# A change to a kernel

A Trainium2 kernel in Tile. Each change is traced through the code before it is run; then its result is given, and at the end why.

## The inputs

From the reference program:

~~~python
D_MODEL = 2048
BATCH = 1
SEQ = 256
DEPTH = 1
DEC_BATCH = 8
DEC_SEQ = 4
PAST_LEN = 1024
PAGE_SIZE = 128
MIX_DIM = D_MODEL
CONV_DIM = MIX_DIM // 2
ATTN_DIM = MIX_DIM - CONV_DIM
HEAD_DIM = 128
N_HEADS = ATTN_DIM // HEAD_DIM
CONV_W = 3
D_FF = 256 * ((8 * D_MODEL // 3 + 255) // 256)
PLE_DIM = 256
Q_BLOCK = 128
N_IN = 3 * CONV_DIM + 3 * ATTN_DIM + N_HEADS
EPS = 1e-6
SCALE = HEAD_DIM ** -0.5
kernel_name = "hymba_fox_shortconv_macaron_step"
_drawn_inputs = setup_inputs
def setup_inputs(seed: int = 0) -> dict:
    key = jax.random.key(seed)
    ks = jax.random.split(key, 32)
    n_pages = PAST_LEN // PAGE_SIZE
    n_used = DEC_BATCH * n_pages
    n_pool = n_used + max(1, n_used // 4)
    nrm = jax.random.normal
    f32 = jnp.float32
    page_table = jax.random.permutation(ks[0], n_pool)[:n_used].reshape(DEC_BATCH, n_pages).astype(jnp.int32)
    def gain(k, n):
        return 1.0 + 0.05 * nrm(k, (DEPTH, n), f32)
    return {
        "x_prompt": nrm(ks[1], (BATCH, SEQ, D_MODEL), f32),
        "x_sample": nrm(ks[2], (DEC_BATCH, DEC_SEQ, D_MODEL), f32),
        "p_prompt": nrm(ks[3], (DEPTH, BATCH, SEQ, PLE_DIM), f32),
        "p_sample": nrm(ks[4], (DEPTH, DEC_BATCH, DEC_SEQ, PLE_DIM), f32),
        "cache_k": nrm(ks[5], (DEPTH, n_pool, PAGE_SIZE, N_HEADS, HEAD_DIM), f32),
        "cache_v": nrm(ks[6], (DEPTH, n_pool, PAGE_SIZE, N_HEADS, HEAD_DIM), f32),
        "cache_logf": jax.nn.log_sigmoid(2.0 + nrm(ks[7], (DEPTH, n_pool, PAGE_SIZE, N_HEADS), f32)),
        "state_conv": nrm(ks[8], (DEPTH, DEC_BATCH, CONV_W - 1, CONV_DIM), f32),
        "page_table": page_table,
        "norm_ffn1": gain(ks[9], D_MODEL),
        "w_ffn1_gate": nrm(ks[10], (DEPTH, D_MODEL, D_FF), f32) * D_MODEL ** -0.5,
        "w_ffn1_up": nrm(ks[11], (DEPTH, D_MODEL, D_FF), f32) * D_MODEL ** -0.5,
        "w_ffn1_down": nrm(ks[12], (DEPTH, D_FF, D_MODEL), f32) * D_FF ** -0.5,
        "norm_mix": gain(ks[13], D_MODEL),
        "w_in": nrm(ks[14], (DEPTH, D_MODEL, N_IN), f32) * D_MODEL ** -0.5,
        "b_f": 2.0 + 0.5 * nrm(ks[15], (DEPTH, N_HEADS), f32),
        "conv_w": nrm(ks[16], (DEPTH, CONV_W, CONV_DIM), f32) * CONV_W ** -0.5,
        "norm_conv_out": gain(ks[17], CONV_DIM),
        "norm_attn_out": gain(ks[18], ATTN_DIM),
        "w_out": nrm(ks[19], (DEPTH, MIX_DIM, D_MODEL), f32) * MIX_DIM ** -0.5,
        "norm_ffn2": gain(ks[20], D_MODEL),
        "w_ffn2_gate": nrm(ks[21], (DEPTH, D_MODEL, D_FF), f32) * D_MODEL ** -0.5,
        "w_ffn2_up": nrm(ks[22], (DEPTH, D_MODEL, D_FF), f32) * D_MODEL ** -0.5,
        "w_ffn2_down": nrm(ks[23], (DEPTH, D_FF, D_MODEL), f32) * D_FF ** -0.5,
        "norm_ple": gain(ks[24], D_MODEL),
        "w_ple_gate": nrm(ks[25], (DEPTH, D_MODEL, D_MODEL), f32) * D_MODEL ** -0.5,
        "w_ple_proj": nrm(ks[26], (DEPTH, PLE_DIM, D_MODEL), f32) * PLE_DIM ** -0.5,
        "norm_final": 1.0 + 0.05 * nrm(ks[27], (D_MODEL,), f32),
    }
def setup_inputs(seed=0):
    import zlib
    import numpy as np
    out = dict(_drawn_inputs(seed))
    spreads = {}
    factors = {'norm_ffn2': 4.126, 'norm_ple': 8.0}
    for name, (base, spread) in spreads.items():
        noise = np.random.default_rng([zlib.crc32(name.encode()), seed]).standard_normal(out[name].shape)
        drawn = base * np.exp(spread * noise) if base else spread * noise
        out[name] = __import__('jax').numpy.asarray(drawn.astype(out[name].dtype))
    for name, factor in factors.items():
        out[name] = (out[name] * factor).astype(out[name].dtype)
    return out
~~~

## The kernel

This version passes the check below. Parts that the changes do not touch are left out, as marked.

~~~python
from contextlib import ExitStack
import numpy as np
import concourse.bass as bass
import concourse.tile as tile
from concourse import mybir
F32 = mybir.dt.float32
F32R = mybir.dt.float32r
I32 = mybir.dt.int32
AF = mybir.ActivationFunctionType
ALU = mybir.AluOpType
AX = mybir.AxisListType
PSUM = bass.MemoryType.PSUM
DRAM = bass.MemoryType.DRAM
P = 128
D = 2048
KT = D // P
SEQ = 256
DB = 8
DT = 4
NS = DB * DT
NT = SEQ + NS
DFF = 5632
NH = 8
CB = 8
PAGES = 8
PLE = 256
EPS = 1e-6
SCALE = P ** -0.5
NEG = -1e30
UE = 2 + SEQ + DB * 6
# ... lines 31 to 36 stand in the diff
    b, h, t = rows // 32, rows % 32 // 4, rows % 4
    parts = []
    def put(name, a):
        a = np.asarray(a, np.float32)
        full = np.zeros((P, a.shape[1]), np.float32)
        full[: a.shape[0]] = a
        at = sum(x.shape[1] for x in parts)
        CONST_COLS[name] = (a.shape[0], at, at + a.shape[1])
# ... lines 45 to 47 left out
    put("meancol", np.full((P, 1), 1.0 / D))
# ... lines 49 to 57 left out
    pb, pg = np.arange(64) // PAGES, np.arange(64) % PAGES
# ... lines 59 to 62 left out
def build(nc, tc, ctx, A, O):
    def pool(name, bufs=1, to=ctx, **k):
        return to.enter_context(tc.tile_pool(name=name, bufs=bufs, reuse_waits="tile", **k))
    v, s, g, pe, sy = nc.vector, nc.scalar, nc.gpsimd, nc.tensor, nc.sync
    cst = pool("cst")
    xp = pool("xp")
    rawp = pool("rawp", RAW)
    wsp = pool("wsp", HALVES)
    drp = pool("drp", space=DRAM)
    ps = pool("ps", 1, space=PSUM)
# ... lines 73 to 85 stand in the diff
    def const(name):
        r, a, b = CONST_COLS[name]
        return C[:r, a:b]
    ident = const("ident")
    gT = cst.tile([P, 120], F32, name="gT")
    G = {}
    def load_gains(names, at, eng):
        rows = sum(A[n].shape[0] for n in names) // P
        t = W["xs" if at == 0 else "f1"][0].tile([rows, P], F32, name=f"gn{at}", bufs=1)
        r = 0
        for name in names:
            n = A[name].shape[0] // P
            d = eng.dma_start(t[r:r + n, :], A[name].rearrange("(k p) -> k p", p=P))
            if eng is sy:
                tc.keep_in_program_order(d)
            G[name] = at + r
            r += n
        return t, at
# ... lines 104 to 108 left out
    def gain(name, k):
        a = G[name] + k
        return gT[:, a:a + 1]
# ... lines 112 to 116 left out
    def small_loads():
        for to, src in ((bf, A["b_f"].rearrange("(h o) -> h o", o=1)),
                        (wf, A["w_in"][:, 6144:6152].rearrange("(k p) c -> p k c", p=P)),
                        (pidx, A["page_table"].rearrange("b (g o) -> (b g) o", o=1)),
                        (ptb, A["page_table"].rearrange("b g -> (b g)").partition_broadcast(P))):
            tc.keep_in_program_order(sy.dma_start(to, src))
        v.tensor_scalar(idx, ptb, float(P), const("iota"), ALU.mult, ALU.add)
    rs = cst.tile([P, NT], F32, name="rs")
    acc = cst.tile([P, NT], F32, name="acc")
    acc2 = cst.tile([P, NT], F32, name="acc2")
    ones = const("ones")
    diag = cst.tile([P, NT], F32, name="diag")
    n0, n1, n2 = (cst.tile([P, 3], F32, name=f"n{i}") for i in range(3))
    v.memset(n0, 1.0)
    def inv_rms(squares, width):
        m = ktbank()
        for j in range(2):
            pe.matmul(m[:, j:j + 1], squares[:, j * P:j * P + P], const("meancol"), start=True, stop=True)
        pe.matmul(m[:NS, 2:3], squares[:, SEQ:], const("meancol"), start=True, stop=True)
        v.tensor_scalar(n0[:, 0:2], m[:, 0:2], float(D // width), EPS, ALU.mult, ALU.add)
        v.tensor_scalar(n0[:NS, 2:3], m[:NS, 2:3], float(D // width), EPS, ALU.mult, ALU.add)
        s.activation(n1, n0, AF.Sqrt)
        v.reciprocal(n2, n1)
        v.scalar_tensor_tensor(n1, n2, -0.5, n0, ALU.mult, ALU.mult)
# ... lines 141 to 150 stand in the diff
        for j, n in enumerate((P, P, NS)):
            c = slice(j * P, j * P + n)
            v.tensor_scalar(diag[:n, c], ident[:n, :n], r[:n, j:j + 1], None, ALU.mult)
            pe.matmul(b[:, c], ones[:n, :P], diag[:n, c], start=True, stop=True)
        v.tensor_copy(out, b[:, :NT])
    def split(hi, lo, x, gcol):
        s.activation(hi, x, AF.Copy, scale=gcol)
        v.scalar_tensor_tensor(lo, x, gcol, hi.bitcast(F32), ALU.mult, ALU.subtract)
    X = {}
    def new_x():
        X["hi"] = xp.tile([P, KT, NT], F32R, name="xh", tag="xh")
        X["lo"] = xp.tile([P, KT, NT], F32R, name="xl", tag="xl")
# ... lines 163 to 175 stand in the diff
    def load_upto(n):
        while state["loaded"] < min(n, len(items)):
            it = items[state["loaded"]]
            if it["kind"] == "w":
                t = rawp.tile([P, it["nk"], 256], F32, name="wraw", tag="raw")
                d = sy.dma_start(t, it["src"].rearrange("(k p) c -> p k c", p=P))
                if state["used"] < 24:
                    tc.keep_in_program_order(d)
            else:
                t = rawp.tile([P, NH * P], F32, name="page", tag="raw")
                g.indirect_dma_start(out=t, out_offset=None, in_=it["src"],
# ... lines 187 to 190 left out
    def split_upto(n):
        while state["split"] < min(n, len(halves)):
# ... lines 193 to 198 left out
            s.activation(hi, x, AF.Copy)
            v.tensor_tensor(lo, x, hi.bitcast(F32), ALU.subtract)
            it["parts"][j] = (hi, lo)
            state["split"] += 1
    def weight(src, k0, nk, c0):
# ... lines 204 to 210 stand in the diff
        for ci, ks in enumerate(chunks):
# ... lines 212 to 218 stand in the diff
                for b in range(2):
                    o = st["ps"][b][:, :NT]
                    for j, k in enumerate(ks):
                        hi, lo = it["parts"][j // 2 * 2]
                        w = slice(b * P, b * P + P)
                        xh, xl = act(k_of(k))
                        f = ci == 0 and j == 0
                        l = last and j == len(ks) - 1
                        pe.matmul(o, hi[:, j % 2, w], xh, start=f, stop=False)
                        pe.matmul(o, hi[:, j % 2, w], xl, start=False, stop=False)
                        pe.matmul(o, lo[:, j % 2, w], xh, start=False, stop=l)
# ... lines 230 to 236 stand in the diff
            out.append(([it], fn))
        return out
    def run_steps():
        for its, _ in steps:
            items.extend(its)
            for it in its:
                if it["kind"] == "w":
                    halves.extend((it, j) for j in range(0, it["nk"], 2))
        for its, fn in steps:
# ... lines 246 to 248 left out
    def do(fn):
        steps.append(([], fn))
    deferred = []
    def defer(fn, chunks=1):
        deferred.append((state["chunk"] + chunks, fn))
    def run_deferred(force=False):
        due = [d for d in deferred if force or d[0] <= state["chunk"]]
        for d in due:
            deferred.remove(d)
        for _, fn in due:
# ... lines 259 to 265 stand in the diff
        for gi, grp in enumerate(groups):
            def start():
                H["hi"] = work().tile([P, 8, NT], F32R, name="hh", tag="hh", bufs=2)
                H["lo"] = work().tile([P, 8, NT], F32R, name="hl", tag="hl", bufs=2)
            do(start)
            for pi, pr in enumerate(grp):
                sg = {}
                def gate(b, o, sg=sg):
                    w = work()
                    t = w.tile([P, NT], F32, name="tg", tag="tg", bufs=2)
                    v.tensor_tensor(t, o, rs, ALU.mult)
                    u = w.tile([P, NT], F32, name="sg", tag="sg", bufs=2)
                    s.activation(u, t, AF.Silu)
                    r = w.tile([P, NT], F32, name="sr", tag="sr", bufs=3)
                    g.tensor_tensor(r, u, rs, ALU.mult)
                    sg[b] = r
                def up(b, o, sg=sg, pi=pi):
                    t = work().tile([P, NT], F32, name="hd", tag="hd", bufs=2)
                    v.tensor_tensor(t, o, sg[b], ALU.mult)
# ... lines 285 to 291 stand in the diff
            lastg = gi == len(groups) - 1
            for ob in range(KT // 2):
                def down(b, o, ob=ob, lastg=lastg):
                    k = 2 * ob + b
                    v.scalar_tensor_tensor(h[:, k, :], o, 0.5, h[:, k, :], ALU.mult, ALU.add)
                    if lastg:
                        if k == 0:
                            new_x()
# ... lines 300 to 306 stand in the diff
        W[name] = (pool(name, to=st, side=side), st)
    def closed(name):
        W.pop(name)[1].close()
    def x_load(c):
        xs = W["xs"][0]
        cs = slice(c * 256, c * 256 + 256)
        xa = xs.tile([P, 2, 256], F32, name="xa", tag="xa", bufs=8)
        xb = xs.tile([NS, 256], F32, name="xb", tag="xb", bufs=8)
        tc.keep_in_program_order(sy.dma_start(xa, A["x_prompt"][:, cs].rearrange("(j p) c -> p j c", p=P)))
        tc.keep_in_program_order(sy.dma_start(xb, A["x_sample"][:, cs]))
        return xa, xb
    def x_turn(k):
        xa, xb = xin[k // 2]
        w = slice(k % 2 * P, k % 2 * P + P)
# ... lines 321 to 325 left out
        split(X["hi"][:, k, :], X["lo"][:, k, :], h[:, k, :], gain("norm_ffn1", k))
    def x_squares(c):
        for k in range(4 * c, 4 * c + 4):
            squares(k, W["xs"][0])
# ... lines 330 to 336 stand in the diff
            x_turn(k)
    def first(i, c):
        run = steps[i][1]
        def fn():
            if c == 0:
                turns(0)
# ... lines 343 to 348 stand in the diff
            if c < 3:
                x_squares(c)
        steps[i] = (steps[i][0], fn)
    for c in range(4):
        first(2 + c, c)
    def later_loads():
        t = load_gains(["norm_mix", "norm_ffn2", "norm_ple", "norm_final", "norm_conv_out", "norm_attn_out", "conv_w"], 16, sy)
        small_loads()
        defer(lambda: turn_gains(*t), 20)
    steps.insert(14, ([], lambda: closed("xs")))
    steps.insert(60, ([], later_loads))
    warm = cst.tile([P, 1], F32, name="warm")
    v.memset(warm, 1.0)
    s.activation(warm, warm, AF.Sqrt)
    a, b = CONST_COLS["ident"][1:]
    s.dma_start(C[:, a:b], A["consts"][:, a:b])
    g1 = load_gains(["norm_ffn1"], 0, s)
    for its, _ in steps[2:6]:
# ... lines 367 to 375 left out
    M = {}
    q, k_, za, zc = [None] * NH, [None] * NH, [None] * NH, [None] * CB
    def ttile(i, dt, name):
        return W["tq"][0].tile([P, NT], dt, name=name, tag=f"t{i}")
# ... lines 380 to 407 left out
        s.activation(e, a, AF.Exp, scale=-1.0)
# ... lines 409 to 422 left out
    def f_past():
# ... lines 424 to 485 left out
    def qk_evac(dst, base, scale, name):
        def fn(i):
            def evac(b, o):
                hh = 2 * i + b
                t = ttile(base + hh, F32, name)
                if scale is None:
                    v.tensor_tensor(t, o, rs, ALU.mult)
                else:
                    v.scalar_tensor_tensor(t, o, scale, rs, ALU.mult, ALU.mult)
                dst[hh] = t
            return evac
        return fn
    def natural(dst_prompt, dst_sample, src):
        t = ktbank()
        pe.transpose(t[:, 0:P], src[:, 0:P], ident)
        pe.transpose(t[:, P:2 * P], src[:, P:2 * P], ident)
        pe.transpose(t[:NS, 2 * P:3 * P], src[:, SEQ:], ident)
        v.tensor_copy(dst_prompt, t[:, :2 * P].rearrange("p (j c) -> p j c", c=P))
        v.tensor_copy(dst_sample, t[:NS, 2 * P:3 * P])
    def k_out(i):
        kp = W["kp"][0]
        kn = kp.tile([P, 2, 256], F32, name="kn", tag="kn", bufs=2)
        ks = kp.tile([NS, 256], F32, name="kns", tag="kns", bufs=2)
        for b in range(2):
            natural(kn[:, :, b * P:b * P + P], ks[:, b * P:b * P + P], k_[2 * i + b])
        c = slice(i * 256, i * 256 + 256)
        g.dma_start(O["k_prompt"][:, c].rearrange("(j p) c -> p j c", p=P), kn)
        g.dma_start(O["k_sample"][:, c], ks)
# ... lines 514 to 520 stand in the diff
                natural(M["vn"][:, :, c], M["vs"][:, c], t)
                if b == 1:
                    c = slice(i * 256, i * 256 + 256)
                    g.dma_start(O["v_prompt"][:, c].rearrange("(j p) c -> p j c", p=P), M["vn"][:, :, c])
                    g.dma_start(O["v_sample"][:, c], M["vs"][:, c])
            defer(out)
        return evac
    def qpad(gi):
        M.setdefault("qp", {})
        for b in range(4):
            t = W["tq"][0].tile([P, NH, 32], F32, name=f"qp{gi}{b}", tag=f"t{24 + 4 * gi + b}")
            g.memset(t, 0.0)
            M["qp"][gi, b] = t
        for hh in range(NH):
# ... lines 535 to 537 left out
    def wide(slot, name):
        return W["mix"][0].tile([P, 9 * P], F32, name=name, tag=f"wide{slot}")
    def fb_load(gi):
        t = wide("ac"[gi], f"Fb{gi}")
        g.dma_start(t[:, :PAGES * P], bass.AP(tensor=FS.tensor, offset=FS.offset + gi * 4 * NH * PAGES * P,
                                              ap=[[PAGES * P, 32], [0, 4], [1, PAGES * P]]))
        M["Fb", gi] = t
        M["s", gi] = wide("ba"[gi], f"s{gi}")[:, :PAGES * P + NS]
# ... lines 546 to 552 stand in the diff
                for b in range(4):
                    pe.transpose(t[:, b * P:b * P + P], its[b]["tile"][:, hh * P:hh * P + P], ident)
                kT = W["kp"][0].tile([P, 512], F32, name="kT", tag="kT", bufs=4)
                if hh % 2:
                    v.tensor_copy(kT, t)
                else:
                    s.activation(kT, t, AF.Copy)
                kTs[hh] = kT
            def score(hh):
                for b in range(4):
                    pe.matmul(sc[32 * b:32 * b + 32, :P], M["qp"][gi, b][:, hh, :], kTs[hh][:, b * P:b * P + P],
# ... lines 564 to 575 left out
    def new_scores(gi):
        sc = ktbank()
        for hh in range(NH):
# ... lines 579 to 582 left out
    def softmax(gi):
        mx = W["mix"][0]
        x = M["s", gi]
        nm = mx.tile([P, 1], F32, name=f"nm{gi}")
        sm = mx.tile([P, 1], F32, name=f"sm{gi}")
        v.tensor_reduce(nm, x, AX.X, ALU.max, negate=True)
        s.activation(x, x, AF.Exp, bias=nm, accum_out=sm)
        ri = mx.tile([P, 1], F32, name=f"ri{gi}")
        v.reciprocal(ri, sm)
        M["hm", gi] = mx.tile([P, NH], F32, name=f"hm{gi}")
        v.tensor_scalar(M["hm", gi], const("headmask"), ri, None, ALU.mult)
    def probs_t(gi):
        pt = wide("cb"[gi], f"PT{gi}")
        x = M["s", gi]
        for j in range(2):
            t = ktbank()
            for i in range(4):
                c = (4 * j + i) * P
                pe.transpose(t[:, i * P:i * P + P], x[:, c:c + P], ident)
            v.tensor_copy(pt[:, j * 512:j * 512 + 512], t)
        t = ktbank()
        pe.transpose(t[:NS, :P], x[:, PAGES * P:], ident)
        v.tensor_copy(pt[:NS, 8 * P:], t[:NS, :P])
        M["PT", gi] = pt
    def v_round(gi, r):
# ... lines 608 to 614 stand in the diff
                              its[b]["tile"][:, e * 512:e * 512 + 512], start=r == 0, stop=False, tile_position=(0, 32 * b))
            if r == PAGES - 1:
                sample_out(gi)
        return (its, fn)
    def sample_out(gi):
        mx = W["mix"][0]
        for e in range(2):
            for b in range(4):
                pe.matmul(M["va", gi][e][32 * b:32 * b + 32, :], M["PT", gi][:NS, 8 * P + 32 * b:8 * P + 32 * b + 32],
                          M["vs"][:, e * 512:e * 512 + 512], start=False, stop=True, tile_position=(0, 32 * b))
        o = mx.tile([P, P], F32, name="so", tag="so", bufs=2)
        for hh in range(NH):
            src = M["va", gi][hh // 4][:, hh % 4 * P:hh % 4 * P + P]
            m = M["hm", gi][:, hh:hh + 1]
            if hh == 0:
                v.tensor_scalar(o, src, m, None, ALU.mult)
# ... lines 631 to 633 left out
    def sample_turn(gi, o):
# ... lines 635 to 639 left out
        if gi == 1:
            for hh in range(NH):
                split(za[hh][0][:, SEQ:], za[hh][1][:, SEQ:], M["oS"][:, hh, :], gain("norm_attn_out", hh))
            sq = mx.tile([P, NH, NS], F32, name="sqS")
            s.activation(sq, M["oS"], AF.Square)
            v.tensor_reduce(acc[:, SEQ:], sq.rearrange("p h n -> p n h"), AX.X, ALU.add)
    def prompt_head(hh):
        w = W["vp"][0]
        bk = w.tile([P, SEQ], F32, name="bk", tag="bk", bufs=2)
        g.dma_start(bk, FP[hh, :].partition_broadcast(P))
        m = w.tile([P, 2, P], F32, name="pm", tag="pm", bufs=1)
        g.tensor_tensor(m[:, 0, :], const("tri"), bk[:, 0:P], ALU.subtract)
        g.tensor_tensor(m[:, 1, :], const("tri"), bk[:, P:], ALU.subtract)
# ... lines 653 to 658 stand in the diff
    def prompt_soft(hh, bk, m, sp, x):
        w = W["vp"][0]
        f0, f1 = M["nat"][:, 16 + hh:17 + hh], M["nat"][:, 24 + hh:25 + hh]
        v.scalar_tensor_tensor(x[:, 0:P], sp[:, 0:P], f0, m[:, 0, :], ALU.add, ALU.add)
        v.scalar_tensor_tensor(x[:, P:2 * P], sp[:, P:2 * P], f1, bk[:, 0:P], ALU.add, ALU.subtract)
        v.scalar_tensor_tensor(x[:, 2 * P:], sp[:, 2 * P:3 * P], f1, m[:, 1, :], ALU.add, ALU.add)
        st = w.tile([P, 6], F32, name="pst", tag="pst", bufs=2)
        for j, c in enumerate((slice(0, P), slice(P, 3 * P))):
            v.tensor_reduce(st[:, j:j + 1], x[:, c], AX.X, ALU.max, negate=True)
            s.activation(x[:, c], x[:, c], AF.Exp, bias=st[:, j:j + 1], accum_out=st[:, 2 + j:3 + j])
        v.reciprocal(st[:, 4:6], st[:, 2:4])
        for j, c in enumerate((slice(0, P), slice(P, 3 * P))):
            v.tensor_scalar(x[:, c], x[:, c], st[:, 4 + j:5 + j], None, ALU.mult)
    def prompt_turn(hh, x):
        w = W["vp"][0]
# ... lines 674 to 676 left out
        pT = w.tile([P, 3 * P], F32, name="pT", tag="pT", bufs=1)
        s.activation(pT, t[:, :3 * P], AF.Copy)
        defer(lambda: prompt_values(hh, pT))
    def prompt_values(hh, pT):
        w = W["vp"][0]
        o = ktbank()
# ... lines 683 to 689 stand in the diff
        else:
            sq = w.tile([P, NT], F32, name="sq", tag="sq", bufs=2)
            s.activation(sq[:, :SEQ], o[:, :SEQ], AF.Square)
            g.tensor_tensor(acc[:, :SEQ], acc[:, :SEQ], sq[:, :SEQ], ALU.add)
    def state_in():
        t = W["fp"][0].tile([16, CB * P], F32, name="stn")
        g.dma_start(t, A["state_conv"])
        b = ktbank()
        for i in range(CB):
            pe.transpose(b[:, 16 * i:16 * i + 16], t[:, i * P:i * P + P], ident[:16, :16])
        M["st"] = cst.tile([P, CB, DB, 2], F32, name="st")
        v.tensor_copy(M["st"].rearrange("p i b t -> p (i b t)"), b[:, :CB * 16])
    def conv_pair(i):
        u = {}
        def cevac(b, o):
            t = W["vp"][0].tile([P, NT], F32, name="tC", tag="tC", bufs=2)
            v.tensor_tensor(t, o, rs, ALU.mult)
# ... lines 707 to 714 left out
            g.tensor_copy(us[:, :, 0:2], M["st"][:, i8])
# ... lines 716 to 738 left out
        def bevac(b, o):
            w = W["vp"][0]
            i8 = 2 * i + b
            t = w.tile([P, NT], F32, name="tB", tag="tB", bufs=3)
# ... lines 743 to 753 left out
            else:
                sq = w.tile([P, NT], F32, name="sq", tag="sq", bufs=2)
                s.activation(sq, t, AF.Square)
                e.tensor_tensor(acc2, acc2, sq, ALU.add)
        ks = list(range(KT))
# ... lines 759 to 764 left out
    def kv_start():
        closed("fp")
        opened("mix")
        mx = W["mix"][0]
# ... lines 769 to 771 left out
        opened("kp")
# ... lines 773 to 775 left out
    def between(fill, marks):
        for i, f in enumerate(fill + [None]):
            for m in marks.get(i, []):
                steps.append(m if isinstance(m, tuple) else ([], m))
            if f is not None:
                steps.append(f)
    ks = list(range(KT))
    win = A["w_in"]
    do(mix_start)
# ... lines 785 to 806 stand in the diff
        at(4 * i + 4, lambda i=i: defer(lambda: k_out(i)))
    at(13, lambda: fb_load(1))
# ... lines 809 to 852 stand in the diff
    do(mix_end)
    ffn(A["w_ffn2_gate"], A["w_ffn2_up"], A["w_ffn2_down"], "norm_ple", lambda: W["f2"][0])
    E = {}
    def ple_start():
        closed("f2")
        opened("pl")
        w = W["pl"][0]
        pa = w.tile([P, 2, PLE], F32, name="pa")
        pb = w.tile([NS, PLE], F32, name="pb")
        g.dma_start(pa, A["p_prompt"].rearrange("(j p) c -> p j c", p=P))
        g.dma_start(pb, A["p_sample"])
        E["hi"] = w.tile([P, 2, NT], F32R, name="ph")
        E["lo"] = w.tile([P, 2, NT], F32R, name="plo")
        for k in range(2):
            t = ktbank()
            c = slice(k * P, k * P + P)
# ... lines 869 to 871 left out
            s.activation(E["hi"][:, k, :], t[:, :NT], AF.Copy)
            v.tensor_tensor(E["lo"][:, k, :], t[:, :NT], E["hi"][:, k, :].bitcast(F32), ALU.subtract)
        E["yn"] = w.tile([P, 2, D], F32, name="yn")
        E["ys"] = w.tile([NS, D], F32, name="ys")
    def ple_pair(i):
        sg = {}
        def gate(b, o):
            w = W["pl"][0]
            t = w.tile([P, NT], F32, name="tg", tag="tg", bufs=2)
# ... lines 881 to 915 stand in the diff
        run_steps()
_INS = {
    "x_prompt": (SEQ, D), "x_sample": (NS, D), "p_prompt": (SEQ, PLE), "p_sample": (NS, PLE),
    "cache_k": (-1, NH * P), "cache_v": (-1, NH * P), "cache_logf": (-1, P * NH), "state_conv": (DB * 2, CB * P),
    "page_table": (DB, PAGES), "norm_ffn1": (D,), "w_ffn1_gate": (D, DFF), "w_ffn1_up": (D, DFF),
    "w_ffn1_down": (DFF, D), "norm_mix": (D,), "w_in": (D, 6152), "b_f": (NH,), "conv_w": (3 * CB * P,),
    "norm_conv_out": (CB * P,), "norm_attn_out": (NH * P,), "w_out": (D, D), "norm_ffn2": (D,),
    "w_ffn2_gate": (D, DFF), "w_ffn2_up": (D, DFF), "w_ffn2_down": (DFF, D), "norm_ple": (D,),
    "w_ple_gate": (D, D), "w_ple_proj": (PLE, D), "norm_final": (D,),
}
_OUTS = [
    ("y_prompt", (SEQ, D), (1, SEQ, D)), ("y_sample", (NS, D), (DB, DT, D)),
    ("k_prompt", (SEQ, NH * P), (1, 1, SEQ, NH, P)), ("v_prompt", (SEQ, NH * P), (1, 1, SEQ, NH, P)),
    ("logf_prompt", (SEQ, NH), (1, 1, SEQ, NH)), ("conv_prompt", (2, CB * P), (1, 1, 2, CB * P)),
    ("k_sample", (NS, NH * P), (1, DB, DT, NH, P)), ("v_sample", (NS, NH * P), (1, DB, DT, NH, P)),
    ("logf_sample", (NS, NH), (1, DB, DT, NH)), ("conv_sample", (DB * 2, CB * P), (1, DB, 2, CB * P)),
]
def kernel(**inputs):
# ... lines 934 to 938 left out
    arrays, A, O = {}, {}, {}
    host = {n: np.ascontiguousarray(np.asarray(inputs[n]).reshape(shape)) for n, shape in _INS.items()}
    host["consts"] = constants()
    for name, a in host.items():
        arrays[f"in_{name}_dram"] = a
        A[name] = nc.dram_tensor(f"in_{name}_dram", a.shape, _mybir.dt.from_np(a.dtype), kind="ExternalInput").ap()
    for i, (name, shape, _) in enumerate(_OUTS):
        O[name] = nc.dram_tensor(f"out_{i}_dram", shape, F32, kind="ExternalOutput").ap()
# ... lines 947 to 950 left out
~~~

## The check

Each version is built for the chip and then run in the instruction-level simulator with its race detector on. The run must end, and the outputs must be finite and agree with the reference within bounds. A version can fail by a data race, a semaphore race, a deadlock, NaN or inf, wrong values, a read of memory that it has not written, or a refusal by the build. The simulator fills memory that was never written with NaN and refuses most reads of bytes that still belong to an earlier tile. Tile gives a tile its slot at its first write; tiles of one tag take their slots in the order in which the code first writes them, while other ready work may be reordered; a deadlock over slots is found when the kernel is built.

## Change 1, to the kernel above

~~~diff
--- before.py
+++ after.py
@@ -31,6 +31,8 @@
 RAW = 8
 HALVES = 5
 MANUAL = False
+BANKS = dict(mm=3, kt=2, sc=1, va=2)
+VSTEP = 8
 CONST_COLS = {}
 def constants():
     rows = np.arange(P)
@@ -73,13 +75,13 @@
     def bank(tag, bufs):
         return ps.tile([P, 512], F32, name=tag, tag=tag, bufs=bufs)
     def mmbank():
-        return bank("mm", 3)
-    spare = {"tags": [("kt", 2), ("va", 2)], "at": 0}
+        return bank("mm", BANKS["mm"])
+    spare = {"tags": ("kt", "sc", "mm"), "at": 0}
     def ktbank():
-        names = [n for n, c in spare["tags"] for _ in range(c)]
+        names = [n for n in spare["tags"] for _ in range(BANKS[n])]
         spare["at"] += 1
         n = names[spare["at"] % len(names)]
-        return bank(n, dict(spare["tags"])[n])
+        return bank(n, BANKS[n])
     cols = A["consts"].shape[1]
     C = cst.tile([P, cols], F32, name="consts")
     h = cst.tile([P, KT, NT], F32, name="h")
@@ -141,10 +143,10 @@
         v.tensor_tensor(n1, n1, n2, ALU.mult)
         v.scalar_tensor_tensor(n2, n1, 1.5, n2, ALU.add, ALU.mult)
         return n2
-    def norm_scale(out, squares, width, chunks):
+    def norm_scale(out, squares, width, chunks, more=2):
         def sums():
             r = inv_rms(squares, width)
-            defer(lambda: spread(out, r))
+            defer(lambda: spread(out, r), more)
         defer(sums, chunks)
     def spread(out, r):
         b = ktbank()
@@ -163,13 +165,13 @@
     def make_x(k, gname, work):
         split(X["hi"][:, k, :], X["lo"][:, k, :], h[:, k, :], gain(gname, k))
         squares(k, work)
-    def squares(k, work):
+    def squares(k, work, last_on_v=2):
         if k == 0:
             s.activation(acc, h[:, k, :], AF.Square)
         else:
             sq = work.tile([P, NT], F32, name="sq", tag="sq", bufs=2)
             s.activation(sq, h[:, k, :], AF.Square)
-            (v if k >= KT - 2 else g).tensor_tensor(acc, acc, sq, ALU.add)
+            (v if k >= KT - last_on_v else g).tensor_tensor(acc, acc, sq, ALU.add)
     steps = []
     items = []
     state = dict(loaded=0, split=0, used=0, halves_used=0, chunk=0)
@@ -204,7 +206,7 @@
         return dict(kind="w", src=src[k0 * P:(k0 + nk) * P, c0:c0 + 256], nk=nk, parts={})
     def page(src, j):
         return dict(kind="p", src=src, j=j)
-    def pair(src, c0, kts, act, evac, k_of=lambda k: k, late=False):
+    def pair(src, c0, kts, act, evac, k_of=lambda k: k, late=0, tag="mm"):
         st = {}
         out = []
         chunks = [kts[i:i + 4] for i in range(0, len(kts), 4)]
@@ -212,7 +214,7 @@
             it = weight(src, ks[0], len(ks), c0)
             def fn(ci=ci, ks=ks, it=it):
                 if ci == 0:
-                    st["ps"] = [mmbank(), mmbank()]
+                    st["ps"] = [bank(tag, BANKS[tag]) for _ in range(2)]
                 last = ci == len(chunks) - 1
                 split_upto(state["halves_used"] + HALVES)
                 state["chunk"] += 1
@@ -230,7 +232,7 @@
                     if b == 0:
                         run_deferred()
                     if last and late:
-                        defer(lambda b=b, o=o: evac(b, o))
+                        defer(lambda b=b, o=o: evac(b, o), late)
                     elif last:
                         evac(b, o)
                 state["halves_used"] += len(ks) // 2
@@ -259,7 +261,7 @@
             fn()
     def xact(k):
         return X["hi"][:, k, :], X["lo"][:, k, :]
-    def ffn(wg, wu, wd, nextgain, work, first=False):
+    def ffn(wg, wu, wd, nextgain, work):
         npairs = DFF // 256
         groups = [range(0, 3), range(3, 6)] + [range(p, p + 4) for p in range(6, npairs, 4)]
         H = {}
@@ -285,7 +287,7 @@
                     k = 2 * pi + b
                     s.activation(H["hi"][:, k, :], t, AF.Copy)
                     v.tensor_tensor(H["lo"][:, k, :], t, H["hi"][:, k, :].bitcast(F32), ALU.subtract)
-                steps.extend(pair(wg, pr * 256, list(range(KT)), xact, gate, late=first and pr == 0))
+                steps.extend(pair(wg, pr * 256, list(range(KT)), xact, gate, **(dict(late=2, tag="va") if pr == 0 else {})))
                 steps.extend(pair(wu, pr * 256, list(range(KT)), xact, up))
             k0 = grp[0] * 2
             nb = 2 * len(grp)
@@ -300,7 +302,7 @@
                         make_x(k, nextgain, work())
                 steps.extend(pair(wd, ob * 256, list(range(k0, k0 + nb)),
                                   lambda k: (H["hi"][:, k, :], H["lo"][:, k, :]), down, k_of=lambda k, k0=k0: k - k0))
-        do(lambda: norm_scale(rs, acc, D, 2))
+        do(lambda: norm_scale(rs, acc, D, 3))
     W = {}
     def opened(name, side="left"):
         st = ExitStack()
@@ -330,7 +332,7 @@
     new_x()
     opened("xs", "right")
     do(lambda: opened("f1"))
-    ffn(A["w_ffn1_gate"], A["w_ffn1_up"], A["w_ffn1_down"], "norm_mix", lambda: W["f1"][0], True)
+    ffn(A["w_ffn1_gate"], A["w_ffn1_up"], A["w_ffn1_down"], "norm_mix", lambda: W["f1"][0])
     do(lambda: closed("f1"))
     def turns(c):
         for k in range(4 * c, 4 * c + 4):
@@ -343,6 +345,7 @@
             if c < 3:
                 defer(lambda: turns(c + 1), 1)
             if c == 3:
+                spare["tags"] = ("kt", "sc")
                 x_squares(3)
                 norm_scale(rs, acc, D, 1)
             run()
@@ -514,7 +517,7 @@
     def v_evac(i):
         def evac(b, o):
             hh = 2 * i + b
-            t = W["kp"][0].tile([P, NT], F32, name="vt", tag="vt", bufs=2)
+            t = W["mix"][0].tile([P, NT], F32, name="vt", tag="vt", bufs=2)
             v.tensor_tensor(t, o, rs, ALU.mult)
             def out():
                 c = slice(hh * P, hh * P + P)
@@ -546,7 +549,7 @@
     def k_round(gi, r):
         its = [page(A["cache_k"], (4 * gi + b) * PAGES + r) for b in range(4)]
         def fn():
-            sc = bank("sc", 1)
+            sc = bank("sc", BANKS["sc"])
             kTs = {}
             def turn(hh):
                 t = ktbank()
@@ -608,7 +611,7 @@
         its = [page(A["cache_v"], (4 * gi + b) * PAGES + r) for b in range(4)]
         def fn():
             if r == 0:
-                M["va", gi] = [bank("va", 2), bank("va", 2)]
+                M["va", gi] = [bank("va", BANKS["va"]), bank("va", BANKS["va"])]
             for e in range(2):
                 for b in range(4):
                     pe.matmul(M["va", gi][e][32 * b:32 * b + 32, :], M["PT", gi][:, r * P + 32 * b:r * P + 32 * b + 32],
@@ -653,6 +656,7 @@
         sp = ktbank()
         pe.matmul(sp[:, 0:P], q[hh][:, 0:P], k_[hh][:, 0:P], start=True, stop=True)
         pe.matmul(sp[:, P:3 * P], q[hh][:, P:SEQ], k_[hh][:, 0:SEQ], start=True, stop=True)
+        za[hh] = (ttile(hh, F32R, f"zah{hh}"), ttile(8 + hh, F32R, f"zal{hh}"))
         x = w.tile([P, 3 * P], F32, name="px", tag="px", bufs=2)
         defer(lambda: prompt_soft(hh, bk, m, sp, x), 0)
         defer(lambda: prompt_turn(hh, x), 3)
@@ -683,7 +687,6 @@
         c = slice(hh * P, hh * P + P)
         pe.matmul(o[:, :SEQ], M["vn"][:, 0, c], pT[:, :SEQ], start=True, stop=False)
         pe.matmul(o[:, P:SEQ], M["vn"][:, 1, c], pT[:, SEQ:], start=False, stop=True)
-        za[hh] = (ttile(hh, F32R, f"zah{hh}"), ttile(8 + hh, F32R, f"zal{hh}"))
         split(za[hh][0][:, :SEQ], za[hh][1][:, :SEQ], o[:, :SEQ], gain("norm_attn_out", hh))
         if hh == 0:
             s.activation(acc[:, :SEQ], o[:, :SEQ], AF.Square)
@@ -785,22 +788,45 @@
     qe = qk_evac(q, 0, SCALE, "q")
     ke = qk_evac(k_, 8, None, "k")
     for i in range(4):
-        steps.extend(pair(win, 3072 + i * 256, ks, xact, qe(i)))
+        steps.extend(pair(win, 3072 + i * 256, ks, xact, qe(i), **(dict(late=2, tag="va") if i == 0 else {})))
         if i == 0:
+            do(f_past)
+        if i == 1:
             do(fgate)
-            do(f_past)
             do(state_in)
     do(lambda: run_deferred(True))
+    do(lambda: spare.update(tags=("kt", "va")))
     do(kv_start)
     fill, marks = [], {}
     def at(i, *fns):
         marks.setdefault(i, []).extend(fns)
+    rsc = cst.tile([P, NT], F32, name="rsc")
+    def out_conv(ob):
+        def evac(b, o):
+            k = 2 * ob + b
+            t = W["vp"][0].tile([P, NT], F32, name="tB", tag="tB", bufs=3)
+            v.tensor_tensor(t, o, rsc, ALU.mult)
+            g.tensor_tensor(h[:, k, :], h[:, k, :], t, ALU.add)
+        return evac
+    def out_attn(ob):
+        def evac(b, o):
+            k = 2 * ob + b
+            w = W["vp"][0]
+            t = w.tile([P, NT], F32, name="tB", tag="tB", bufs=3)
+            v.tensor_tensor(t, o, rs, ALU.mult)
+            v.tensor_tensor(h[:, k, :], h[:, k, :], t, ALU.add)
+            if k == 0:
+                new_x()
+            make_x(k, "norm_ffn2", w)
+        return evac
     for i in range(4):
         fill += pair(win, 4096 + i * 256, ks, xact, ke(i))
     for i in range(4):
         fill += pair(win, 5120 + i * 256, ks, xact, v_evac(i))
     for i in range(CB // 2):
         fill += conv_pair(i)
+    for ob in range(KT // 2):
+        fill += pair(A["w_out"], ob * 256, list(range(8)), lambda k: zc[k], out_conv(ob), late=1 if ob == 0 else 0)
     for r in range(PAGES):
         at(1 + 3 * r // 2, k_round(0, r))
     for i in range(4):
@@ -809,44 +835,20 @@
     for r in range(PAGES):
         at(13 + 3 * r // 2, k_round(1, r))
     at(17, lambda: new_scores(0), lambda: new_scores(1), lambda: softmax(0))
-    at(26, lambda: softmax(1), lambda: spare.update(tags=[("kt", 2), ("sc", 1)]), lambda: probs_t(0))
+    at(26, lambda: softmax(1), lambda: spare.update(tags=("kt", "sc")), lambda: probs_t(0))
+    at(33, lambda: closed("kp"), lambda: opened("vp"))
     at(30, lambda: probs_t(1))
     for r in range(2 * PAGES):
-        at(27 + 7 * r // 2 - r // 8, v_round(r // PAGES, r % PAGES))
-    at(33, lambda: closed("kp"), lambda: opened("vp"))
+        at(27 + VSTEP * r // 2, v_round(r // PAGES, r % PAGES))
     for hh in range(NH):
-        at(35 + 5 * hh, lambda hh=hh: prompt_head(hh))
+        at(36 + 6 * hh, lambda hh=hh: prompt_head(hh))
+    at(80, lambda: norm_scale(rsc, acc2, CB * P, 2, 1))
+    at(93, lambda: norm_scale(rs, acc, CB * P, 1))
     between(fill, marks)
-    rsa = cst.tile([P, NT], F32, name="rsa")
-    do(lambda: run_deferred(True))
-    do(lambda: spare.update(tags=[("kt", 2), ("va", 2)]))
-    do(lambda: norm_scale(rs, acc2, CB * P, 2))
-    def out_conv(ob):
-        def evac(b, o):
-            k = 2 * ob + b
-            t = W["vp"][0].tile([P, NT], F32, name="tB", tag="tB", bufs=3)
-            v.tensor_tensor(t, o, rs, ALU.mult)
-            g.tensor_tensor(h[:, k, :], h[:, k, :], t, ALU.add)
-        return evac
-    def out_attn(ob):
-        def evac(b, o):
-            k = 2 * ob + b
-            w = W["vp"][0]
-            t = w.tile([P, NT], F32, name="tB", tag="tB", bufs=3)
-            v.tensor_tensor(t, o, rsa, ALU.mult)
-            v.tensor_tensor(h[:, k, :], h[:, k, :], t, ALU.add)
-            if k == 0:
-                new_x()
-            make_x(k, "norm_ffn2", w)
-        return evac
-    for ob in range(KT // 2):
-        steps.extend(pair(A["w_out"], ob * 256, list(range(8)), lambda k: zc[k], out_conv(ob), late=ob == 0))
-        if ob == 0:
-            do(lambda: norm_scale(rsa, acc, CB * P, 3))
     for ob in range(KT // 2):
         steps.extend(pair(A["w_out"], ob * 256, list(range(8, 16)), lambda k: za[k - 8], out_attn(ob)))
     def mix_end():
-        norm_scale(rs, acc, D, 2)
+        norm_scale(rs, acc, D, 3)
         for n in ("vp", "mix", "tq"):
             closed(n)
         opened("f2")
@@ -881,35 +883,44 @@
             v.tensor_tensor(t, o, rs, ALU.mult)
             u = w.tile([P, NT], F32, name="sg", tag="sg", bufs=3)
             s.activation(u, t, AF.Sigmoid)
+            if i == KT // 2 - 1 and b == 1:
+                tc.keep_in_program_order(s.activation(warm, warm, AF.Sqrt))
             sg[b] = u
         def proj(b, o):
             k = 2 * i + b
             w = W["pl"][0]
             v.tensor_tensor(sg[b], o, sg[b], ALU.mult)
             v.tensor_tensor(h[:, k, :], h[:, k, :], sg[b], ALU.add)
-            y = w.tile([P, NT], F32, name="yt", tag="yt", bufs=3)
-            s.activation(y, h[:, k, :], AF.Copy, scale=gain("norm_final", k))
-            squares(k, w)
-            if k == KT - 1:
-                s.activation(warm, warm, AF.Sqrt)
+            y = w.tile([P, NT], F32, name="yt", tag="yt", bufs=4)
+            if k < KT - 2:
+                s.activation(y, h[:, k, :], AF.Copy, scale=gain("norm_final", k))
+                squares(k, w)
+            else:
+                squares(k, w, 1)
+                v.tensor_scalar(y, h[:, k, :], gain("norm_final", k), None, ALU.mult)
             c = slice(k * P, k * P + P)
-            defer(lambda: natural(E["yn"][:, :, c], E["ys"][:, c], y))
-        return (pair(A["w_ple_gate"], i * 256, ks, xact, gate)
+            defer(lambda: natural(E["yn"][:, :, c], E["ys"][:, c], y), 2)
+        return (pair(A["w_ple_gate"], i * 256, ks, xact, gate, **(dict(late=1, tag="va") if i == 0 else {}))
                 + pair(A["w_ple_proj"], i * 256, [0, 1], lambda k: (E["hi"][:, k, :], E["lo"][:, k, :]), proj))
     do(ple_start)
     for i in range(KT // 2):
         steps.extend(ple_pair(i))
     def finish():
         w = W["pl"][0]
+        r = inv_rms(acc, D)
         run_deferred(True)
-        r = inv_rms(acc, D)
         yp = O["y_prompt"].rearrange("(j p) c -> p j c", p=P)
-        for c in (slice(0, D // 2), slice(D // 2, D)):
+        for i in range(4):
+            c = slice(i * 512, i * 512 + 512)
             v.tensor_scalar(E["yn"][:, 0, c], E["yn"][:, 0, c], r[:, 0:1], None, ALU.mult)
-            s.activation(E["yn"][:, 1, c], E["yn"][:, 1, c], AF.Copy, scale=r[:, 1:2])
+            if i % 2:
+                s.activation(E["yn"][:, 1, c], E["yn"][:, 1, c], AF.Copy, scale=r[:, 1:2])
+            else:
+                v.tensor_scalar(E["yn"][:, 1, c], E["yn"][:, 1, c], r[:, 1:2], None, ALU.mult)
+                c2 = slice(i * 512, i * 512 + 1024)
+                s.activation(E["ys"][:, c2], E["ys"][:, c2], AF.Copy, scale=r[:NS, 2:3])
             sy.dma_start(yp[:, :, c], E["yn"][:, :, c])
-        g.tensor_scalar(E["ys"], E["ys"], r[:NS, 2:3], None, ALU.mult)
-        sy.dma_start(O["y_sample"], E["ys"])
+        s.dma_start(O["y_sample"], E["ys"])
         closed("pl")
     do(finish)
     with (tc.manual_schedule(engines={mybir.EngineType.PE}) if MANUAL else ExitStack()):
~~~

### Trace

**Step 1. The hunks in order.**
- `BANKS` (mm 3, kt 2, sc 1, va 2) and `VSTEP = 8` are added.
- `mmbank` and `ktbank` take counts from `BANKS`. The first spare tags become kt, sc, mm.
- `norm_scale` gets `more=2`, the distance from sums to spread. `squares` gets `last_on_v`.
- `pair` gets a numeric `late` and a `tag`. Its two banks come from that tag.
- `ffn`: pair 0's gate uses va with `late=2`. The closing norm has chunks 3.
- `first`, c == 3: spare tags become kt, sc.
- `vt` moves from pool kp to mix. The sc and va counts are named.
- The `za` tile calls move from `prompt_values` to `prompt_head`.
- q pair 0 uses va with `late=2`. `f_past` now precedes `fgate`, which comes after pair 1. Spare is kt, va before `kv_start`.
- `out_conv` joins `fill`, with `rsc`. The norms become marks 80 and 93. V rounds and prompt heads are respaced.
- `mix_end` norm has chunks 3.
- Final part: a warm Sqrt after the last Sigmoid, `yt` bufs 4, naturals deferred by 2, gate 0 on va with `late=1`, and output scaling in four pieces.

**Step 2. PSUM space.** 3 + 2 + 1 + 2 = 8 banks of 2 KiB. The Trainium skill gives eight banks per partition, and `[P, 512]` F32 is one bank. The total is exactly full, and each tag always uses the same count.

**Step 3. Start of ffn1: is `rs` written before the gate reads it?** With c == 3, `norm_scale(rs, acc, D, 1)` runs at chunk 3, so sums is due at 4. `run()` sets chunk 4, and after b = 0 `run_deferred()` calls sums, which appends spread, due 6. Only then does `defer(lambda b=b, o=o: evac(b, o), late)` append gate b = 0 and b = 1, due 6. `due` keeps list order, so spread is emitted first. The up pair covers chunks 5 to 8, so `sg[b]` exists at 8. Banks: the gate holds both va slots, and spare no longer names va. Spare could hit mm only before chunk 4; the up pair takes mm at chunk 5, after the turns of chunks 0 to 3. Nothing is held across.

**Step 4. ffn2 and q pair 0.** With the norm made at chunk c, sums comes at c+3 and spread at c+5. Gate or q pair 0 ends at c+4 and is due at c+6, so the value is there. q pair 1 evacuates at c+8 and `fgate` follows that, so a read of `rs` in it sees the new scale. At its old place, c+4, it would have read the old one.

**Step 5. Does `f_past` need anything from `fgate`?** The bodies of both are mostly left out. The printed lines show no read of a `fgate` product in `f_past`, so the swap cannot be judged further. After `fgate` eight chunks remain before `run_deferred(True)` and `closed("fp")`, enough for short chains of deferrals.

**Step 6. ple gate 0.** Sums at c+3, spread due c+5. The gate's last chunk is c+4, so its evacuations are due c+5, behind spread. The proj pair has one chunk, c+5: matmuls of b = 0, then `run_deferred()` (spread, gate 0, gate 1), then `evac(0, o)` reading `sg[0]`. The order holds by one position. `squares(0)` overwrites `acc` only after sums was emitted at c+3.

**Step 7. Length of `fill`.** k gives 16 and v gives 16. `conv_pair`'s return is left out; three products of 16 k-tiles would be 12 chunks each, 48 in all, ending at 80. That agrees with mark 80. Eight `out_conv` pairs of two chunks make 96.

**Step 8. `rsc`.** Mark 80 runs at chunk c before fill 80. Sums is due c+2 and spread one later, at c+3. `out_conv(0)` covers c+1 and c+2. In c+2, sums appends spread before the evacuations are appended, all due c+3. So `rsc` is written before `v.tensor_tensor(t, o, rsc, ALU.mult)`. Could mm run out? Pair 0 holds two slots. In c+3, pair 1's first tile takes the third, the evacuations run, and then b = 1 is written into a freed slot. Its first write follows the reads in code order, so there is no cycle.

**Step 9. Attention norm.** Mark 93: sums at fill 93, spread at 95, first `out_attn` evacuation at 97. The old `rs` was last read by conv, at 79. Is `acc` complete? The last head is at 36 + 42 = 78; soft runs at 78, turn at 80, values at 81. The last V round is at 27 + 60 = 87, and `sample_out(1)` follows there. Its turn, partly unprinted, needs to land by 92; even a few chunks of deferral fit. `n2` is shared: written at 82, read at 83, written again at 93. No overlap.

**Step 10. V rounds and va.** Rounds 0 to 7 are at 27, 31, ..., 55; rounds 8 to 15 at 59, ..., 87. Spare leaves va at 26. `PT0` is built at 26 and `PT1` at 30. `M["vs"]` is finished by fill 32, and the first `sample_out` is at 55. ffn2's gate takes va after both groups are read.

**Step 11. Is `za` given its slot too early, while `q[hh]` is still read?** A slot is given at the first write, which remains `split` in `prompt_values`. The sample half is written at 87 or later, after all eight `za` exist. q and k tiles have their last reads in the `prompt_head` matmuls just above, and `new_scores` at 17 is long past. The move changes no bytes.

**Step 12. Pools.** kp closes at mark 33. The last v evacuation is at 31, with its deferred `out` at 32; `vt` is in mix anyway. vp opens at 33, before the first conv evacuation at 35. The mix scope holds 2 × 1152 = 2304 bytes more beside vp; `rsc` replaces `rsa` one for one, and pl grows by 1152 bytes. Several tiles of mix and tq are unprinted, so the SBUF total cannot be formed.

**Step 13. Prompt buffers.** Heads are six apart and turn and values finish within four, so `px` (2) and `pT` (1) are free in time. `sp` on kt or sc is read in the next `run_deferred`; the sc rounds ended at 23.

**Step 14. Finish.** `yt` takes two tiles per five chunks and is read after two, so four suffice. `squares(14, w, 1)` adds on g and `squares(15, w, 1)` on v, all in SBUF. `inv_rms` now comes before the forced naturals; `acc` is complete, and those naturals do not touch `n2`. `c2` is 0:1024 at i = 0 and 1024:2048 at i = 2, so `ys` is wholly scaled before its DMA. `v.tensor_scalar` with a `[P, 1]` gain is legal. `warm` has its own bytes.

**Step 15. Weighing.** No printed line gives a fault. The riskiest new access is ple gate 0 reading `rs` in the same chunk as spread; it closes because sums appended spread one chunk before the gate was deferred. What remains are the unseen `fgate`/`f_past` swap and 2304 more bytes beside vp. The forecast is that the version will pass.

Verdict before the run: it passes the check (chance of passing: 80 in 100).

### Result

The version passed the check.

## Why change 1 passed

A near version read memory that it had not written, or went out of bounds:

~~~text
RuntimeError: Attempt to read data for sbuf tensor vs_10942 (id: 1722) accessed memory that's potentially conflicting with
  - wl_10179 (line 390, 
~~~

From that version to this one (the hunks that bear on the fault; 19 others are left out):

~~~diff
--- before.py
+++ after.py
@@ -818,11 +822,10 @@
     for i in range(4):
         fill += pair(win, 4096 + i * 256, ks, xact, ke(i))
-    for i in range(3):
+    for i in range(4):
         fill += pair(win, 5120 + i * 256, ks, xact, v_evac(i))
     for i in range(CB // 2):
         fill += conv_pair(i)
-    fill += pair(win, 5120 + 3 * 256, ks, xact, v_evac(3))
     for ob in range(KT // 2):
-        fill += pair(A["w_out"], ob * 256, list(range(8)), lambda k: zc[k], out_conv(ob))
+        fill += pair(A["w_out"], ob * 256, list(range(8)), lambda k: zc[k], out_conv(ob), late=1 if ob == 0 else 0)
     for r in range(PAGES):
         at(1 + 3 * r // 2, k_round(0, r))
@@ -833,19 +836,18 @@
         at(13 + 3 * r // 2, k_round(1, r))
     at(17, lambda: new_scores(0), lambda: new_scores(1), lambda: softmax(0))
-    at(26, lambda: softmax(1), lambda: spare.update(tags=[("kt", 2), ("sc", 1)]), lambda: probs_t(0))
-    at(29, lambda: closed("kp"), lambda: opened("vp"))
+    at(26, lambda: softmax(1), lambda: spare.update(tags=("kt", "sc")), lambda: probs_t(0))
+    at(33, lambda: closed("kp"), lambda: opened("vp"))
     at(30, lambda: probs_t(1))
     for r in range(2 * PAGES):
         at(27 + VSTEP * r // 2, v_round(r // PAGES, r % PAGES))
     for hh in range(NH):
-        at(33 + 6 * hh if hh < 6 else 78 + 4 * (hh - 6), lambda hh=hh: prompt_head(hh))
-    at(76, lambda: norm_scale(rsc, acc2, CB * P, 2))
+        at(36 + 6 * hh, lambda hh=hh: prompt_head(hh))
+    at(80, lambda: norm_scale(rsc, acc2, CB * P, 2, 1))
     at(93, lambda: norm_scale(rs, acc, CB * P, 1))
     between(fill, marks)
-    do(lambda: spare.update(tags=[("kt", 2), ("va", 2)]))
     for ob in range(KT // 2):
         steps.extend(pair(A["w_out"], ob * 256, list(range(8, 16)), lambda k: za[k - 8], out_attn(ob)))
     def mix_end():
-        norm_scale(rs, acc, D, 2)
+        norm_scale(rs, acc, D, 3)
         for n in ("vp", "mix", "tq"):
             closed(n)
~~~

The easiest place to break is the read of `M["vs"]` in `sample_out`, whose matmul takes `M["vs"][:, e * 512:e * 512 + 512]`. Group 0 gets there at round 7. With `VSTEP = 8` that is mark 27 + 28 = 55.

In this version `for i in range(4)` puts all four V pairs in fills 16 to 31. `defer(out)` writes the last columns in fill 32, so 22 fills (33 to 54) lie between that write and the read at mark 55.

The near version had `for i in range(3)` there and appended `v_evac(3)` after the conv pairs. By 12 chunks per conv pair (their return is left out), its V pair 3 filled 76 to 79, and columns 768 to 1023 of `vs` were written in fill 80. Both versions read at 55, so the `e = 1` matmul met unwritten bytes. The message names `vs_10942` as the tensor read and `wl_10179` as the possible conflict. That these are the bytes of an earlier tile is likely, since the message is cut short.

The rule comes from the code and the stated check: a read emitted before the write has no producer to wait for, and Tile cannot order it after one. The near version closed `kp` at 29; here it closes at 33, after the last V deferral. Chip behaviour: not run.

The trace in hindsight. The forecast was right. Step 10 decided it: "`M["vs"]` is finished by fill 32, and the first `sample_out` is at 55" is the relation that the near version breaks, though step 15 ranked another access as riskiest.

One false count, step 9: "written at 82, read at 83". In the fill numbering which that step uses for 93 and 95, mark 80 puts the sums in fill 81 and `spread` in fill 82. The conclusion of no overlap stands.

Step 5 rested on the unprinted bodies of `fgate` and `f_past`, step 7 on the unprinted return of `conv_pair`, step 9 partly on `sample_turn`, and step 12 on unprinted tiles. The pass settles the swap and the SBUF fit for the simulator and build.

To carry over. When projections are reordered among interleaved attention rounds, compute the fill at which the last column slice of each shared tile is written, deferral included, and compare it with the mark of the first read spanning all columns.
